# A change to a kernel

A Trainium2 kernel in Tile for eight cores. Each change is traced through the code before it is run; then its result is given, and at the end why.

## The inputs

From the reference program:

~~~python
D_MODEL = 1024
BATCH = 1
SEQ = 512
DEPTH = 1
D_MIX = D_MODEL
D_ATTN = D_MIX // 2
D_LRU = D_MIX - D_ATTN
HEAD_DIM = 64
N_ATTN_HEADS = D_ATTN // HEAD_DIM
N_LRU_BLOCKS = 8
LRU_BLOCK = D_LRU // N_LRU_BLOCKS
CONV_WIDTH = 4
RG_C = 8.0
MOBA_BLOCK = 256
MOBA_TOPK = 3
Q_CHUNK = 32
D_IN = 4 * D_ATTN + 2 * D_LRU
EPS = 1e-6
kernel_name = "hybrid_moba_rglru_adaln"
_drawn_inputs = setup_float32
def setup_float32(seed: int = 0) -> dict:
    key = jax.random.key(0)
    ks = jax.random.split(key, 20)
    f32 = jnp.float32
    L = DEPTH
    nrm = lambda k, shape, s: jax.random.normal(k, shape, f32) * s
    u = jax.random.uniform(ks[13], (L, D_LRU), f32, 0.9, 0.999)
    a0 = u ** (1.0 / RG_C)
    return {
        "x": jax.random.normal(ks[0], (BATCH, SEQ, D_MODEL), f32),
        "c": jax.random.normal(ks[1], (BATCH, D_MODEL), f32),
        "norm_w": 1.0 + nrm(ks[2], (L, D_MODEL), 0.05),
        "ada_w": nrm(ks[3], (L, D_MODEL, 3 * D_MODEL), D_MODEL ** -0.5),
        "ada_b": nrm(ks[4], (L, 3 * D_MODEL), 0.01),
        "w_in": nrm(ks[5], (L, D_MODEL, D_IN), D_MODEL ** -0.5),
        "conv_w": nrm(ks[6], (L, CONV_WIDTH, D_LRU), CONV_WIDTH ** -0.5),
        "conv_b": nrm(ks[7], (L, D_LRU), 0.01),
        "rg_a_w": nrm(ks[8], (L, N_LRU_BLOCKS, LRU_BLOCK, LRU_BLOCK), LRU_BLOCK ** -0.5),
        "rg_a_b": nrm(ks[9], (L, D_LRU), 0.01),
        "rg_x_w": nrm(ks[10], (L, N_LRU_BLOCKS, LRU_BLOCK, LRU_BLOCK), LRU_BLOCK ** -0.5),
        "rg_x_b": nrm(ks[11], (L, D_LRU), 0.01),
        "rg_lambda": jnp.log(a0) - jnp.log1p(-a0),
        "attn_out_norm_w": 1.0 + nrm(ks[14], (L, D_ATTN), 0.05),
        "lru_out_norm_w": 1.0 + nrm(ks[15], (L, D_LRU), 0.05),
        "w_out": nrm(ks[16], (L, D_MIX, D_MODEL), D_MIX ** -0.5),
        "final_norm_w": 1.0 + nrm(ks[17], (D_MODEL,), 0.05),
    }
def setup_float32(seed=0):
    import zlib
    import numpy as np
    out = dict(_drawn_inputs(seed))
    spreads = {}
    factors = {'ada_b': 4.631,
     'conv_b': 8.0,
     'rg_a_b': 59.939,
     'rg_x_b': 23.333,
     'attn_out_norm_w': 3.379,
     'lru_out_norm_w': 3.894}
    for name, (base, spread) in spreads.items():
        noise = np.random.default_rng([zlib.crc32(name.encode()), seed]).standard_normal(out[name].shape)
        drawn = base * np.exp(spread * noise) if base else spread * noise
        out[name] = __import__('jax').numpy.asarray(drawn.astype(out[name].dtype))
    for name, factor in factors.items():
        out[name] = (out[name] * factor).astype(out[name].dtype)
    return out
def setup_inputs():
    return {k: jnp.asarray(v).astype(jnp.bfloat16) for k, v in setup_float32(0).items()}
~~~

## The kernel

This version passes the check below.

~~~python
import numpy as np
import ml_dtypes
from contextlib import ExitStack
from concourse import mybir
import concourse.bass as bass
from concourse.libnrt import PhysicalAddress, get_dma_mask_from_physical, logical_to_physical_core_id
AL = mybir.AluOpType
AF = mybir.ActivationFunctionType
BF = mybir.dt.bfloat16
F32 = mybir.dt.float32
AX = mybir.AxisListType
R8 = ("core_a", "core_b", "hbm")
G = [list(range(8))]
NEG = -1.0e30
EPS = 1e-6
LNEXP = "natural_log_exp_and_others"
def input_shard_spec():
    return {
        "x": (None, R8, None),
        "c": (None, R8),
        "ada_w": (None, R8, None),
        "conv_w": (None, None, R8),
        "conv_b": (None, R8),
        "rg_a_w": (None, R8, None, None),
        "rg_x_w": (None, R8, None, None),
        "rg_a_b": (None, R8),
        "rg_x_b": (None, R8),
        "rg_lambda": (None, R8),
        "attn_out_norm_w": (None, R8),
        "lru_out_norm_w": (None, R8),
    }
def _alibi_rows():
    pos = np.arange(512)
    hi, lo = (pos // 256) * 256.0, pos % 256.0
    one = np.ones(512)
    aug = []
    for h in range(8):
        s = 2.0 ** -(h + 1)
        q = np.stack([one, one, -s * hi, -s * lo])
        k = np.stack([s * hi, s * lo, one, one])
        aug.append(np.stack([q, k], axis=1))
    return np.stack(aug).astype(ml_dtypes.bfloat16)
def _consts():
    p, c = np.arange(128)[:, None], np.arange(128)[None, :]
    mats = [p == c, p // 2 == c // 2, p % 64 == c % 64, p // 64 == c // 64]
    return np.concatenate([m.astype(np.float32) for m in mats], axis=1).astype(ml_dtypes.bfloat16)
def _masks():
    p, c = np.arange(128)[:, None], np.arange(128)[None, :]
    return np.where(c <= p, 0.0, NEG).astype(ml_dtypes.bfloat16)
def kernel(tc, ins, outs):
    nc = tc.nc
    V, S, P, T, Y = nc.vector, nc.scalar, nc.gpsimd, nc.tensor, nc.sync
    out = outs[0]
    aug_d = nc.inline_tensor(_alibi_rows(), name="augtab")
    cst_d = nc.inline_tensor(_consts(), name="csttab")
    msk_d = nc.inline_tensor(_masks(), name="msktab")
    with ExitStack() as es:
        sb = es.enter_context(tc.sbuf_pool(name="sb", bufs=1))
        ps = es.enter_context(tc.psum_pool(name="ps", bufs=1))
        pid = Y.partition_id()
        es.enter_context(tc.manual_schedule())
        def st(shape, dt, name):
            return sb.tile(shape, dt, name=name)
        def pt_(shape, dt, name, tag):
            return ps.tile(shape, dt, name=name, tag=tag)
        xs = st([128, 512], BF, "xs")
        aw = [st([128, 2048], BF, "aw0"), st([128, 1024], BF, "aw2")]
        ccol = st([128, 1], BF, "ccol")
        XL, Q, K, ZA, ZL, VV = range(6)
        seg = {XL: 4, Q: 0, K: 1, ZA: 3, ZL: 5, VV: 2}
        wxl = st([128, 8, 64], BF, "wxl")
        wqq = st([128, 8, 64], BF, "wqq")
        wkk = st([128, 8, 64], BF, "wkk")
        wzz = st([128, 8, 128], BF, "wzz")
        wvv = st([128, 8, 64], BF, "wvv")
        wt = {XL: wxl[:], Q: wqq[:], K: wkk[:], ZA: wzz[:, :, 0:64], ZL: wzz[:, :, 64:128], VV: wvv[:]}
        qkT = st([69, 2, 512], BF, "qkT")
        qT, kT = qkT[:, 0], qkT[:, 1]
        sv0 = st([32, 128], BF, "sv0")
        sv1 = st([6, 128], BF, "sv1")
        sv2 = st([2, 128], BF, "sv2")
        rg = st([128, 192], BF, "rg")
        wo = [st([128, 2, 1024], BF, f"wo{i}") for i in range(4)]
        fnb = st([128, 512], BF, "fnb")
        xr = st([128, 512], BF, "xr")
        cst = st([128, 512], BF, "cst")
        ident, pair, pair64, bones = (cst[:, 128 * i:128 * i + 128] for i in range(4))
        mq = st([128, 128], BF, "mq")
        wz = st([128, 512], BF, "wz")
        e1 = st([128, 8, 16], F32, "e1")
        e2 = st([128, 8, 8], F32, "e2")
        xg = [st([128, 8, 128], BF, f"xg{i}") for i in range(4)]
        yr = st([128, 8, 2, 64], BF, "yr")
        P.dma_start(out=cst[:, 0:256], in_=cst_d[:, 0:256])
        ces = ExitStack()
        cc = ces.enter_context(tc.collective(replica_groups=G, sems=7,
                                             shared_outs=[e1[:], e2[:], yr[:]] + [t[:] for t in xg]))
        wv = ins["w_in"][0].rearrange("(k p) (s h d) -> s h p k d", p=128, s=6, h=8)
        def load_wi(s):
            Y.dma_start(out=wt[s], in_=wv[seg[s]][bass.ds(pid, 1)][0])
        def dup(n):
            return ins[n][0:1, :].unsqueeze(1).to_broadcast([1, 2, 64])
        Y.dma_start(out=xs[:], in_=ins["x"][0].rearrange("t (h f) -> (t h) f", h=2))
        Y.dma_start(out=aw[0][:], in_=ins["ada_w"][0][:, 0:2048])
        for s in (XL, Q):
            load_wi(s)
        S.dma_start(out=ccol[:], in_=ins["c"][0].rearrange("(p o) -> p o", o=1))
        P.dma_start(out=sv0[24:32, :], in_=ins["norm_w"][0].rearrange("(g p) -> g p", p=128))
        S.preload_act_table_set(LNEXP)
        P.dma_start(out=sv0[0:24, :], in_=ins["ada_b"][0].rearrange("(g p) -> g p", p=128))
        P.dma_start(out=sv1[0:2, :], in_=ins["conv_w"][0].rearrange("(a b) d -> a (b d)", a=2))
        P.dma_start(out=rg[0:64, 0:64], in_=ins["rg_a_w"][0, 0])
        P.dma_start(out=rg[0:64, 64:128], in_=ins["rg_x_w"][0, 0])
        P.dma_start(out=sv1[5:6, :].rearrange("o (r d) -> o r d", r=2), in_=dup("rg_lambda"))
        for i, n in enumerate(["conv_b", "rg_a_b", "rg_x_b"]):
            Y.dma_start(out=sv1[2 + i:3 + i, :].rearrange("o (r d) -> o r d", r=2), in_=dup(n))
        V.memset(wz[:], 0.0)
        eps = st([128, 1], F32, "eps")
        V.memset(eps[:], EPS)
        x2 = st([128, 516], BF, "x2")
        V.memset(x2[:, 0:4], 0.0)
        vn = st([128, 4, 65], BF, "vn")
        V.memset(vn[:, :, 64:65], 1.0)
        wps = pt_([128, 512], F32, "wps", "b0")
        def warm(n, cols=512):
            for _ in range(n):
                T.matmul(wps[:, 0:cols], lhsT=wz[:, 0:128], rhs=wz[:, 0:cols], start=True, stop=True)
        warm(5)
        warm(1, 256)
        sq = st([128, 256], BF, "sq")
        sq2 = st([128, 256], BF, "sq2")
        xsb = st([128, 1], BF, "xsb")
        xsb2 = st([128, 1], BF, "xsb2")
        with nc.allow_low_precision(reason="sums of squares in bf16 feed a second accumulation in fp32"):
            V.scalar_tensor_tensor(sq[:], xs[:, 0:256], 1.0, xs[:, 0:256], op0=AL.mult, op1=AL.mult, accum_out=xsb[:, 0:1])
            S.activation(sq2[:], xs[:, 256:512], AF.Square, accum_out=xsb2[:])
        sps = pt_([128, 1], F32, "sps", "b1")
        T.matmul(sps[:], lhsT=pair, rhs=xsb[:], start=True, stop=False)
        T.matmul(sps[:], lhsT=pair, rhs=xsb2[:], start=False, stop=True)
        warm(5, 256)
        t1 = st([128, 1], F32, "t1")
        S.activation(t1[:], ccol[:], AF.Exp, scale=-1.0)
        rx = st([128, 1], F32, "rx")
        S.activation(rx[:], sps[:], AF.Ln, scale=1.0 / 1024, bias=eps[:])
        S.activation(rx[:], rx[:], AF.Exp, scale=-0.5)
        V.tensor_scalar_add(t1[:], t1[:], 1.0)
        V.reciprocal(t1[:], t1[:])
        sc = st([128, 1], BF, "sc")
        V.tensor_mul(sc[:], t1[:], ccol[:])
        mps = pt_([128, 64], F32, "mps", "b3")
        def mod_part(lo, hi):
            for g in range(lo, hi):
                T.matmul(mps[:, g:g + 1], lhsT=aw[0][:, 128 * g:128 * g + 128], rhs=sc[:], start=True, stop=True)
        xh = st([128, 512], BF, "xh")
        V.tensor_scalar_mul(xh[:], xs[:], rx[:])
        xht = [st([128, 2, 64], BF, f"xht{i}") for i in range(4)]
        xtp = [pt_([128, 2, 64, 2], BF, f"xtp{i}", t) for i, t in ((0, "b2"), (1, "b7"))]
        for q in range(4):
            T.transpose(xtp[q // 2][:, q % 2].rearrange("p t h -> p (t h)"), xh[:, 128 * q:128 * q + 128], ident)
        V.tensor_copy(xht[0][:], xtp[0][:, :, :, 0])
        S.copy(xht[1][:], xtp[1][:, :, :, 0])
        V.tensor_copy(xht[2][:], xtp[0][:, :, :, 1])
        S.copy(xht[3][:], xtp[1][:, :, :, 1])
        mod_part(0, 16)
        m1 = st([128, 16], F32, "m1")
        V.tensor_copy(m1[:], mps[:, 0:16])
        def send_x(i):
            return cc.remote_dma_broadcast_einops(xg[i][:], xht[i][:].rearrange("p q t -> p (q t)"),
                                                  remote_sem=cc.sems[1 + i], repeat="R p f -> S p R f")
        i2 = [send_x(0)]
        i1 = cc.remote_dma_broadcast_einops(e1[:], m1[:], remote_sem=cc.sems[0], repeat="R p f -> S p R f")
        i2 += [send_x(i) for i in range(1, 4)]
        cc.wait_inc(cc.sems[0], i1, acquire=[e1[:]])
        for i in range(4):
            cc.wait_inc(cc.sems[1 + i], i2[i], acquire=[xg[i][:]])
        svp = pt_([128, 40], BF, "svp", "b6")
        T.transpose(svp[:, 0:32], sv0[:], ident[0:32, 0:32])
        cv = st([128, 64], F32, "cv")
        V.tensor_copy(cv[:, 0:32], svp[:, 0:32])
        warm(8)
        S.copy(rg[64:128, 0:128], rg[0:64, 0:128])
        for h in range(2):
            P.tensor_copy(rg[64 * h:64 * h + 64, 128:192], ident[64 * h:64 * h + 64, 64 * h:64 * h + 64])
        lB = st([128, 192], BF, "lB")
        lA = st([128, 192], BF, "lA")
        md = st([128, 24], F32, "md")
        V.tensor_reduce(md[:, 0:16], e1[:].rearrange("p r g -> p g r"), axis=AX.X, op=AL.add)
        V.memset(wkk[0:1, 0:1, 0:1], 0.0)
        load_wi(K)
        load_wi(VV)
        Y.dma_start(out=mq[:], in_=msk_d[:, :])
        Y.dma_start(out=cst[:, 256:512], in_=cst_d[:, 256:512])
        Y.dma_start(out=qkT[65:69], in_=aug_d[bass.ds(pid, 1)][0])
        for i, n in enumerate(["attn_out_norm_w", "lru_out_norm_w"]):
            Y.dma_start(out=sv2[i:i + 1, :].rearrange("o (r d) -> o r d", r=2), in_=dup(n))
        load_wi(ZA)
        load_wi(ZL)
        Y.dma_start(out=aw[1][:], in_=ins["ada_w"][0][:, 2048:3072])
        def load_wo(qs):
            for q in qs:
                for h in range(2):
                    Y.dma_start(out=wo[q][64 * h:64 * h + 64],
                                in_=ins["w_out"][0][512 * h + 128 * q:512 * h + 128 * q + 128, :].rearrange("(r d) c -> d r c", d=64))
        load_wo(range(3))
        V.tensor_add(md[:, 0:16], md[:, 0:16], cv[:, 0:16])
        sca = st([128, 8], F32, "sca")
        V.scalar_tensor_tensor(sca[:], md[:, 8:16], 1.0, cv[:, 24:32], op0=AL.add, op1=AL.mult)
        hT = [st([128, 512], BF, f"hT{k}") for k in range(8)]
        def make_h(k, on_act, lo=0, hi=8):
            o = hT[k][:].rearrange("p (r t) -> p r t", r=8)[:, lo:hi]
            i_ = xg[k // 2][:].rearrange("p r (k t) -> p r k t", k=2)[:, lo:hi, k % 2]
            if on_act:
                S.activation(o, i_, AF.Identity, scale=sca[:, k:k + 1], bias=md[:, k:k + 1])
            else:
                V.tensor_scalar(o, i_, sca[:, k:k + 1], md[:, k:k + 1], op0=AL.mult, op1=AL.add)
        for k in (0, 1, 3):
            make_h(k, False)
        make_h(2, True)
        T.transpose(svp[:, 32:38], sv1[:], ident[0:6, 0:6])
        V.tensor_copy(cv[:, 40:46], svp[:, 32:38])
        cvb = st([128, 1], BF, "cvb")
        make_h(5, False)
        make_h(4, True)
        V.tensor_copy(cvb[:], cv[:, 42:43])
        make_h(7, True, 0, 4)
        make_h(6, False)
        make_h(7, False, 4, 8)
        ab = st([128, 1], F32, "ab")
        S.activation(ab[:], cv[:, 45:46], AF.Abs)
        S.activation(ab[:], ab[:], AF.Exp, scale=-1.0)
        S.activation(ab[:], ab[:], AF.Ln, bias=1.0)
        P.tensor_scalar(lB[:], rg[:], cv[:, 40:41], 1.0, op0=AL.mult, op1=AL.mult)
        P.tensor_scalar(lA[:], rg[:], cv[:, 41:42], 1.0, op0=AL.mult, op1=AL.mult)
        pxl = [pt_([128, 256], F32, f"pxl{i}", f"b{i}") for i in range(2)]
        pqq = pt_([128, 256], F32, "pqq", "b2")
        pkk = [pt_([128, 256], F32, f"pkk{i}", t) for i, t in enumerate(("b4", "b3"))]
        gbp = pt_([128, 2], F32, "gbp", "b5")
        def proj(s, k):
            for i in range(2):
                dst = {XL: pxl[i], Q: pqq, K: pkk[i]}[s]
                T.matmul(dst[64 * i:64 * i + 64, :], lhsT=wt[s][:, k], rhs=hT[k][:, 256 * i:256 * i + 256],
                         start=(k == korder[0]), stop=(k == korder[7]))
        korder = (0, 1, 3, 2, 5, 4, 6, 7)
        for n, k in enumerate(korder):
            proj(XL, k)
            if n in (2, 3, 4, 5):
                proj(Q, korder[n - 2])
        for g in range(2):
            for h in range(2):
                T.matmul(gbp[64 * h:64 * h + 64, g:g + 1], lhsT=rg[0:64, 64 * g:64 * g + 64], rhs=cvb[0:64, :],
                         start=True, stop=True)
        for k in korder[4:]:
            proj(Q, k)
        for k in korder:
            proj(K, k)
        mn = st([128, 1], F32, "mn")
        V.tensor_scalar(mn[:], cv[:, 45:46], -1.0, 0.0, op0=AL.mult, op1=AL.max)
        n8 = st([128, 1], F32, "n8")
        V.tensor_copy(x2[0:64, 4:260], pxl[0][0:64, :])
        S.copy(x2[0:64, 260:516], pxl[1][64:128, :])
        V.tensor_copy(x2[64:128, 259:515], pxl[1][64:128, :])
        S.copy(x2[64:128, 3:259], pxl[0][0:64, :])
        V.tensor_add(mn[:], mn[:], ab[:])
        ngb = st([128, 2], F32, "ngb")
        V.scalar_tensor_tensor(ngb[:], gbp[:], -1.0, cv[:, 43:45], op0=AL.mult, op1=AL.subtract)
        ogs = [st([128, n, 512], BF, f"og{n}_{i}") for i, n in enumerate((3, 4))]
        og = [ogs[g][:, k] for g, k in ((0, 0), (0, 1), (0, 2), (1, 0), (1, 1), (1, 2), (1, 3))]
        P.memset(qT[64:65, :], 0.0)
        P.memset(kT[64:65, :], 1.0)
        for t in og[:3]:
            P.memset(t, 0.0)
        vp_ = []
        def proj_v(j):
            if not vp_:
                vp_.append(pt_([128, 4, 64], F32, "vp", "b0"))
            vp = vp_[0]
            for k in range(8):
                T.matmul(vp[:, j], lhsT=hT[k][:, 128 * j:128 * j + 128], rhs=wvv[:, k, :], start=(k == 0), stop=(k == 7))
        gp = [pt_([128, 256], F32, f"gp{g}", t) for g, t in enumerate(("b5", "b6", "b7"))]
        for g in range(3):
            for h in range(2):
                dst = gp[g][64 * h:64 * h + 64, :]
                T.matmul(dst, lhsT=lA[:, 64 * g:64 * g + 64], rhs=x2[:, 256 * h + 3:256 * h + 259], start=True, stop=False)
                T.matmul(dst, lhsT=lB[:, 64 * g:64 * g + 64], rhs=x2[:, 256 * h + 1:256 * h + 257], start=False, stop=True)
        S.activation(qT[0:64, 256:512], pqq[64:128, :], AF.Copy, scale=0.125)
        V.tensor_scalar_mul(qT[0:64, 0:256], pqq[0:64, :], 0.125)
        V.tensor_copy(kT[0:64, 0:256], pkk[0][0:64, :])
        S.copy(kT[0:64, 256:512], pkk[1][64:128, :])
        V.tensor_scalar_mul(n8[:], mn[:], -8.0)
        n16 = st([128, 1], F32, "n16")
        V.tensor_scalar_mul(n16[:], mn[:], -16.0)
        eg = st([128, 2, 256], F32, "eg")
        ix = st([128, 256], F32, "ix")
        V.tensor_scalar_add(ix[:], gp[2][:], cv[:, 42:43])
        S.activation(eg[:, 0], gp[0][:], AF.Exp, scale=-1.0, bias=ngb[:, 0:1])
        S.activation(eg[:, 1], gp[1][:], AF.Exp, scale=-1.0, bias=ngb[:, 1:2])
        S.activation(eg[:], eg[:], AF.Ln, bias=1.0)
        S.activation(eg[:, 0], eg[:, 0], AF.Exp, scale=-1.0)
        S.activation(eg[:, 1], eg[:, 1], AF.Exp, scale=-1.0)
        P.tensor_mul(ix[:], ix[:], eg[:, 1])
        la = st([128, 256], F32, "la")
        na2 = st([128, 256], F32, "na2")
        S.activation(na2[:], eg[:, 0], AF.Exp, scale=n16[:])
        S.activation(la[:], eg[:, 0], AF.Exp, scale=n8[:])
        nm = st([128, 4], BF, "nm")
        rp = pt_([128, 4, 128], F32, "rp", "b3")
        pt = st([128, 4, 4, 128], BF, "pt")
        stags = {3: "b1", 2: "b2", 1: "b4", 0: "b5"}
        ttags = {3: "b6", 2: "b1", 1: "b2", 0: "b4"}
        def score_mm(i):
            n = 128 * (i + 1)
            sp = pt_([128, 512], F32, f"sp{i}", stags[i])[:, 0:n]
            T.matmul(sp, lhsT=qT[:, 128 * i:128 * i + 128], rhs=kT[:, 0:n], start=True, stop=False)
            T.matmul(sp[:, n - 128:n], lhsT=ident, rhs=mq, start=False, stop=True)
            return sp
        def scores(i):
            V.tensor_reduce(nm[:, i:i + 1], score_mm(i), axis=AX.X, op=AL.max, negate=True)
        def maxrow(i):
            T.matmul(rp[:, i], lhsT=nm[:, i:i + 1].to_broadcast([128, 128]), rhs=ident, start=True, stop=True)
        def setrow(i, n=1):
            V.tensor_copy(qT[64:65, 128 * i:128 * (i + n)], rp[64:65, i:i + n].rearrange("p i t -> p (i t)"))
        def scoresT(i):
            tp = pt_([128, 4, 128], F32, f"tp{i}", ttags[i])[:, 0:i + 1]
            for j in range(i + 1):
                T.matmul(tp[:, j], lhsT=kT[:, 128 * j:128 * j + 128], rhs=qT[:, 128 * i:128 * i + 128], start=True, stop=True)
            tps[i] = tp
        tps = {}
        def exps(i):
            S.activation(pt[:, i, 0:i + 1], tps[i], AF.Exp)
            P.affine_select(pt[:, i, i], pt[:, i, i], pattern=[[1, 128]], compare_op=AL.is_ge, fill=0.0, base=0, channel_multiplier=-1)
        l1 = st([128, 256], F32, "l1")
        bb = st([128, 256], F32, "bb")
        hh = st([128, 256], F32, "hh")
        h0 = st([128, 1], F32, "h0")
        hn = st([128, 256], BF, "hn")
        sg = st([128, 512], BF, "sg")
        sl = st([64, 256], BF, "sl")
        pay = st([128, 8, 2, 64], BF, "pay")
        def four(ap):
            return ap.rearrange("p (s t) -> p s t", s=4)
        def proj_z(t, lo, hi):
            for k in range(lo, hi):
                T.matmul(pz[t][:], lhsT=wzz[:, k], rhs=hT[k][:, 256 * t:256 * t + 256], start=(k == 0), stop=(k == 7))
        m2 = st([128, 8], F32, "m2")
        for i in (3, 2):
            scores(i)
        sp10 = [score_mm(i) for i in (1, 0)]
        S.activation(l1[:], na2[:], AF.Ln, scale=float(2.0 ** -23 - 1.0), bias=1.0)
        S.activation(l1[:], l1[:], AF.Exp, scale=0.5)
        proj_v(0)
        proj_v(1)
        maxrow(3)
        setrow(3)
        proj_v(2)
        maxrow(2)
        proj_v(3)
        scoresT(3)
        exps(3)
        V.tensor_reduce(nm[:, 1:2], sp10[0], axis=AX.X, op=AL.max, negate=True)
        setrow(2)
        V.tensor_reduce(nm[:, 0:1], sp10[1], axis=AX.X, op=AL.max, negate=True)
        scoresT(2)
        exps(2)
        for i in (1, 0):
            maxrow(i)
        ms2 = pt_([128, 10], F32, "ms2", "b5")
        T.matmul(ms2[:, 8:10], lhsT=sv2[:], rhs=ident[0:2, 0:2], start=True, stop=True)
        for g in range(8):
            T.matmul(ms2[:, g:g + 1], lhsT=aw[1][:, 128 * g:128 * g + 128], rhs=sc[:], start=True, stop=True)
        V.tensor_copy(vn[:, :, 0:64], vp_[0][:])
        setrow(0, 2)
        pz = [pt_([128, 256], F32, f"pz{t}", t_) for t, t_ in enumerate(("b7", "b0"))]
        proj_z(0, 0, 3)
        for i in (1, 0):
            scoresT(i)
            exps(i)
        V.tensor_mul(bb[:], l1[:], ix[:])
        V.tensor_copy(m2[:], ms2[:, 0:8])
        V.tensor_copy(cv[:, 46:48], ms2[:, 8:10])
        i3 = cc.remote_dma_broadcast_einops(e2[:], m2[:], remote_sem=cc.sems[5], repeat="R p f -> S p R f")
        V.memset(wo[3][0:1, 0, 0:1], 0.0)
        load_wo([3])
        for h in range(2):
            Y.dma_start(out=xr[64 * h:64 * h + 64, :], in_=ins["x"][0][:, 512 * h:512 * h + 512])
            Y.dma_start(out=fnb[64 * h:64 * h + 64, :],
                        in_=ins["final_norm_w"][512 * h:512 * h + 512].unsqueeze(0).to_broadcast([64, 512]))
        V.tensor_tensor_scan(hh[0:64, :], la[0:64, :], bb[0:64, :], 0.0, op0=AL.mult, op1=AL.add)
        for t in og[3:5]:
            P.memset(t, 0.0)
        V.tensor_copy(h0[64:128, :], hh[0:64, 255:256])
        V.tensor_tensor_scan(hh[64:128, :], la[64:128, :], bb[64:128, :], h0[64:128, :], op0=AL.mult, op1=AL.add)
        proj_z(0, 3, 8)
        proj_z(1, 0, 4)
        S.preload_act_table_set("silu_and_others")
        P.tensor_scalar(hn[:], hh[:], cv[:, 47:48], 1.0, op0=AL.mult, op1=AL.mult)
        def lru_sq(h):
            hs = slice(64 * h, 64 * h + 64)
            if h:
                V.tensor_mul(pay[64:128, 4:8, 1], four(hh[hs, :]), four(hh[hs, :]))
            else:
                S.activation(pay[64:128, 0:4, 1], four(hh[hs, :]), AF.Square)
        S.activation(sl[:], pz[0][64:128, :], AF.Silu)
        S.activation(sg[0:64, 0:256], pz[0][0:64, :], AF.Silu)
        wps1 = pt_([128, 512], F32, "wps1", "b2")
        def warm1(n, cols=512):
            for _ in range(n):
                T.matmul(wps1[:, 0:cols], lhsT=wz[:, 0:128], rhs=wz[:, 0:cols], start=True, stop=True)
        yq = st([128, 4, 64], BF, "yq")
        pv = pt_([128, 4, 65], F32, "pv", "b5")
        yt = [pt_([64, 512], BF, f"yt{h}", ("b6", "b1")[h]) for h in range(2)]
        def attn_out(h):
            for i in (2 * h + 1, 2 * h):
                for j in range(i + 1):
                    T.matmul(pv[:, i], lhsT=pt[:, i, j], rhs=vn[:, j], start=(j == 0), stop=(j == i))
        def attn_t(h, b):
            for i in (2 * b + 1, 2 * b):
                T.transpose(yt[h][:, 128 * i:128 * i + 128], yq[:, i], ident)
        attn_out(1)
        attn_out(0)
        proj_z(1, 4, 8)
        S.activation(sg[:, 256:512], pz[1][:], AF.Silu)
        lru_sq(0)
        rc = st([128, 4, 1], F32, "rc")
        V.reciprocal(rc[:], pv[:, :, 64:65])
        for h in (1, 0):
            V.tensor_mul(yq[:, 2 * h:2 * h + 2], pv[:, 2 * h:2 * h + 2, 0:64], rc[:, 2 * h:2 * h + 2].to_broadcast([128, 2, 64]))
        def pay_lru(h):
            (V if h else P).tensor_mul(pay[64:128, 4 * h:4 * h + 4, 0], four(hn[64 * h:64 * h + 64, :]),
                                       four(sg[64:128, 256:512] if h else sl[:]))
        pay_lru(0)
        lru_sq(1)
        og_rest = og[5:]
        sgw = st([64, 512], BF, "sgw")
        V.tensor_scalar_mul(sgw[:, 0:256], sg[0:64, 0:256], cv[0:64, 46:47])
        for b in (1, 0):
            attn_t(0, b)
            attn_t(1, b)
        cc.wait_inc(cc.sems[5], i3, acquire=[e2[:]])
        gm = st([128, 8], F32, "gm")
        gmb = st([128, 8], BF, "gmb")
        V.tensor_reduce(gm[:], e2[:].rearrange("p r g -> p g r"), axis=AX.X, op=AL.add)
        V.tensor_scalar_mul(sgw[:, 256:512], sg[0:64, 256:512], cv[0:64, 46:47])
        pay_lru(1)
        def eight(ap):
            return ap.rearrange("p (s t) -> p s t", s=8)
        S.activation(pay[0:64, :, 1], eight(yt[0][:]), AF.Square)
        V.tensor_mul(pay[0:64, :, 0], eight(yt[1][:]), eight(sgw[:]))
        V.tensor_add(gmb[:], gm[:], cv[:, 16:24])
        warm1(3)
        gtp = pt_([8, 128], BF, "gtp", "b4")
        T.transpose(gtp[:], gmb[:], ident)
        S.preload_act_table_set("abs_reciprocal_sqrt_and_small")
        i1 = cc.remote_dma_broadcast_einops(yr[:].rearrange("p s a t -> p s (a t)"), pay[:].rearrange("p s a t -> p s (a t)"),
                                            remote_sem=cc.sems[6], rearrange="R p S f -> S p R f")
        gts = st([8, 128], BF, "gts")
        V.tensor_copy(gts[:], gtp[:])
        gbb = pt_([128, 4, 128], F32, "gbb", "b7")
        for m in range(8):
            hf = m // 4
            T.matmul(gbb[64 * hf:64 * hf + 64, m % 4], lhsT=ident[0:8, m:m + 1].to_broadcast([8, 64]), rhs=gts[:], start=True, stop=True)
        gb = st([128, 512], BF, "gb")
        S.copy(gb[:], gbb[:].rearrange("p m c -> p (m c)"))
        warm1(2)
        for t in og_rest:
            P.memset(t, 0.0)
        cc.wait_inc(cc.sems[6], i1, acquire=[yr[:]])
        ces.close()
        ssn = pt_([128, 64], F32, "ssn", "b6")
        for r in range(8):
            T.matmul(ssn[:], lhsT=bones, rhs=yr[:, r, 1], start=(r == 0), stop=(r == 7))
        zcol = [slice(0, 160), slice(160, 352), slice(352, 512)]
        za = pt_([128, 160], F32, "za", "b1")
        zb = pt_([128, 160], F32, "zb", "b3")
        zp = [None] + [pt_([128, n], F32, f"zp{n}", t) for n, t in ((192, "b4"), (160, "b5"))]
        yn = st([128, 8, 64], BF, "yn")
        rsb = st([128, 64], BF, "rsb")
        for r in range(8):
            for hf in range(2):
                for b, dst in enumerate((za, zb)):
                    bs = slice(64 * b, 64 * b + 64)
                    T.matmul(dst[64 * hf:64 * hf + 64, :], lhsT=yr[bs, r, 0],
                             rhs=wo[r // 2][bs, r % 2, 512 * hf:512 * hf + 160], start=(r == 0), stop=(r == 7))
        S.activation(rsb[:], ssn[:], AF.Abs_reciprocal_sqrt, scale=1.0 / 512, bias=eps[:])
        for h in range(2):
            V.tensor_mul(yn[:, 4 * h:4 * h + 4], yr[:, 4 * h:4 * h + 4, 0], rsb[:].unsqueeze(1).to_broadcast([128, 4, 64]))
        ssp = pt_([128, 2], F32, "ssp", "b0")
        for hf in range(2):
            T.matmul(ssp[64 * hf:64 * hf + 64, :], lhsT=rsb[:], rhs=ident[:, 0:128:64], start=True, stop=True)
        rs = st([128, 2], F32, "rs")
        S.copy(rs[:], ssp[:])
        for c in (1, 2):
            lo, hi = zcol[c].start, zcol[c].stop
            for r in range(8):
                for hf in range(2):
                    T.matmul(zp[c][64 * hf:64 * hf + 64, :], lhsT=yn[:, r], rhs=wo[r // 2][:, r % 2, 512 * hf + lo:512 * hf + hi],
                             start=(r == 0), stop=(r == 7))
        uL = st([128, 160], F32, "uL")
        u = st([128, 160], BF, "u")
        z1 = st([128, 512], BF, "z1")
        z = st([128, 512], BF, "z")
        zq = st([128, 512], BF, "zq")
        zss = st([128, 3], BF, "zss")
        zf = st([128, 512], BF, "zf")
        def gate_z(c):
            V.tensor_mul(z1[:, zcol[c]], zp[c][:] if c else u[:], gb[:, zcol[c]])
        def add_x(c, e=V):
            e.tensor_add(z[:, zcol[c]], z1[:, zcol[c]], xr[:, zcol[c]])
        S.activation(uL[:], zb[:], AF.Copy, scale=rs[:, 1:2])
        V.scalar_tensor_tensor(u[:], za[:], rs[:, 0:1], uL[:], op0=AL.mult, op1=AL.add)
        gate_z(0)
        gate_z(1)
        add_x(0, P)
        gate_z(2)
        add_x(1)
        add_x(2)
        with nc.allow_low_precision(reason="sums of squares in bf16 feed a second accumulation in fp32"):
            for c in (0, 1):
                S.activation(zq[:, zcol[c]], z[:, zcol[c]], AF.Square, accum_out=zss[:, c:c + 1])
            V.scalar_tensor_tensor(zq[:, zcol[2]], z[:, zcol[2]], 1.0, z[:, zcol[2]], op0=AL.mult, op1=AL.mult,
                                   accum_out=zss[:, 2:3])
        V.tensor_mul(zf[:], z[:], fnb[:])
        zsp = pt_([128, 1], F32, "zsp", "b0")
        for c in (0, 1, 2):
            T.matmul(zsp[:], lhsT=pair64, rhs=zss[:, c:c + 1], start=(c == 0), stop=(c == 2))
        rz = st([128, 1], F32, "rz")
        S.activation(rz[:], zsp[:], AF.Abs_reciprocal_sqrt, scale=1.0 / 1024, bias=eps[:])
        of = st([128, 512], BF, "of")
        V.tensor_scalar_mul(of[:], zf[:], rz[:])
        ov = out[0].rearrange("(r t) (h f) -> r h t f", r=8, h=2)
        Y.dma_start(out=ov[0], in_=of[:])
        with tc.collective(replica_groups=G, shared_outs=og, sems=7) as cc:
            for arm in tc.SwitchCoreId([mybir.EngineType.Pool]):
                rank = arm.logical % 8
                phys = [logical_to_physical_core_id(arm.logical - rank + r, arm.node_id_4) for r in range(8)]
                root = PhysicalAddress.from_phys(phys[0], node_id=arm.node_id_4)
                masks = [get_dma_mask_from_physical(p, phys[0]) for p in phys]
                if rank:
                    cc.remote_dma(og[rank - 1], of[:], remote_sem=cc.sems[rank - 1], pid=root.pnc,
                                  routing_id=root.rid, dma_engine_mask=masks[rank])
                else:
                    cc.wait_entry_barrier(synchronizes=og)
                    for r in range(1, 8):
                        cc.wait_inc(cc.sems[r - 1], bin(masks[r]).count("1"), acquire=[og[r - 1]])
        ow = out[0].rearrange("(r t) (h f) -> h t r f", r=8, h=2)
        for g, lo, hi in ((0, 1, 4), (1, 4, 8)):
            for h in range(2):
                Y.dma_start(out=ow[h, :, lo:hi], in_=ogs[g][64 * h:64 * h + 64])
~~~

## The check

Each version is built for the chip and then run in the instruction-level simulator with its race detector on. The run must end, and the outputs must be finite and agree with the reference within bounds. A version can fail by a data race, a semaphore race, a deadlock, NaN or inf, wrong values, a read of memory that it has not written, or a refusal by the build. The simulator fills memory that was never written with NaN and refuses most reads of bytes that still belong to an earlier tile. Tile gives a tile its slot at its first write; tiles of one tag take their slots in the order in which the code first writes them, while other ready work may be reordered; a deadlock over slots is found when the kernel is built.

## Change 1, to the kernel above

~~~diff
--- before.py
+++ after.py
@@ -263,10 +263,7 @@
         V.tensor_add(mn[:], mn[:], ab[:])
         ngb = st([128, 2], F32, "ngb")
         V.scalar_tensor_tensor(ngb[:], gbp[:], -1.0, cv[:, 43:45], op0=AL.mult, op1=AL.subtract)
-        ogs = [st([128, n, 512], BF, f"og{n}_{i}") for i, n in enumerate((3, 4))]
-        og = [ogs[g][:, k] for g, k in ((0, 0), (0, 1), (0, 2), (1, 0), (1, 1), (1, 2), (1, 3))]
-        P.memset(qT[64:65, :], 0.0)
-        P.memset(kT[64:65, :], 1.0)
+        og = [st([128, 512], BF, f"og{r}")[:] for r in range(1, 8)]
         for t in og[:3]:
             P.memset(t, 0.0)
         vp_ = []
@@ -541,7 +538,7 @@
                     cc.wait_entry_barrier(synchronizes=og)
                     for r in range(1, 8):
                         cc.wait_inc(cc.sems[r - 1], bin(masks[r]).count("1"), acquire=[og[r - 1]])
-        ow = out[0].rearrange("(r t) (h f) -> h t r f", r=8, h=2)
-        for g, lo, hi in ((0, 1, 4), (1, 4, 8)):
-            for h in range(2):
-                Y.dma_start(out=ow[h, :, lo:hi], in_=ogs[g][64 * h:64 * h + 64])
+        for r in (1, 2, 5, 6, 7):
+            Y.dma_start(out=ov[r], in_=og[r - 1])
+        for r in (4, 3):
+            P.dma_start(out=ov[r], in_=og[r - 1])
~~~

### Trace

1. Hunks, in order.
 - Hunk 1a replaces `ogs` (tiles `og3_0` [128,3,512] and `og4_1` [128,4,512]) and the seven views `og` with seven tiles `og1` to `og7`, each [128,512] BF. Each has its own name and so its own tag in pool `sb`.
 - Hunk 1b deletes `P.memset(qT[64:65, :], 0.0)` and `P.memset(kT[64:65, :], 1.0)`, which touch partition 64 of `qkT` [69,2,512].
 - Hunk 2 replaces four stores through `ow` from `ogs[g]` with seven stores through `ov[r]` from `og[r - 1]`: five on Y (r = 1, 2, 5, 6, 7) and two on P (r = 4, 3).

2. Space and shape of the new tiles. Before: 3·1024 + 4·1024 = 7168 bytes per partition. After: 7·1024 = 7168 bytes. There is no growth, and each `og[k]` is still a [128,512] access pattern. Space closes by equality.

3. Is every `og` still initialised under its new name? `for t in og[:3]: P.memset(t, 0.0)` covers indices 0 to 2, `for t in og[3:5]` covers 3 and 4, and `og_rest = og[5:]` covers 5 and 6. That is all seven, each full width. Off the root, no data arrives in `og`, so the stores there read zeros, which are written bytes. No unwritten read arises here.

4. Receive side. `rank` 1 sends to `og[0]` with `cc.sems[0]`; rank 4 sends to `og[3]` with `cc.sems[3]`; rank 7 sends to `og[6]` with `cc.sems[6]`. The root runs `cc.wait_inc(cc.sems[r - 1], bin(masks[r]).count("1"), acquire=[og[r - 1]])` for r = 1 to 7. Sender and waiter agree in index, one semaphore per sender, and `sems=7` is unchanged. `shared_outs=og` and `synchronizes=og` now name seven separate tiles rather than views of two, with the same list length.

5. Stores. `ov = out[0].rearrange("(r t) (h f) -> r h t f", r=8, h=2)` gives `ov[r]` the shape [2,64,512], against a source [128,512] whose partition is 64h + t. `Y.dma_start(out=ov[0], in_=of[:])` has that same pairing, so shapes agree. The list 1, 2, 5, 6, 7, 4, 3 with `ov[0]` covers rows r = 0 to 7 once each, so no two stores overlap in DRAM. The source SBUF pattern steps partitions in dim 0 only.

6. Could a P store run ahead of its data? The arms wait on Pool, with `acquire=[og[r - 1]]` on the wait for each r. The stores for r = 4 and 3 are written after the collective closes and read the acquired tiles. A Pool DMA without cast or transpose is legal on SWDGE. Both sides are BF, provided `out` is, which the existing `ov[0]` store from `of` on Y already requires, because a casting DMA is legal only from GpSimd. No failure appears in this hunk.

7. Now the deleted memsets: who else writes partition 64 of `qkT`? The writers of the tile are:
 - `Y.dma_start(out=qkT[65:69], in_=aug_d[bass.ds(pid, 1)][0])`: partitions 65 to 68.
 - `S.activation(qT[0:64, 256:512], ...)` and `V.tensor_scalar_mul(qT[0:64, 0:256], ...)`: partitions 0 to 63 of `qT`.
 - `V.tensor_copy(kT[0:64, 0:256], ...)` and `S.copy(kT[0:64, 256:512], ...)`: partitions 0 to 63 of `kT`.
 - `setrow`: `V.tensor_copy(qT[64:65, 128 * i:128 * (i + n)], ...)`, partition 64 of `qT` only.
 Nothing writes `kT[64:65]` at all. `qT[64:65]` gets bytes only from `setrow`.

8. Was either memset moved elsewhere? The first hunk header is 263,10 to 263,7, and the second is 541 to 538. The shift of 3 equals the first hunk's net removal, so the code between is unchanged, and the code before line 263 is unshifted with no hunk. The two lines are gone.

9. First reader. `for i in (3, 2): scores(i)` calls `score_mm(3)`: n = 512, `T.matmul(sp, lhsT=qT[:, 384:512], rhs=kT[:, 0:512], start=True, stop=False)`. `qT[:]` and `kT[:]` span all 69 partitions, so the contraction includes partition 64. `qT[64, 384:512]` is not yet written, because `setrow(3)` comes later and itself needs `rp` from `maxrow(3)`, which needs `nm[:, 3:4]` from this very matmul. `kT[64, 0:512]` is never written. Both operands therefore read unwritten bytes.

10. Could a schedule or an overlay supply those bytes? Tile `qkT` has its own name in `sb` with `bufs=1`, so no named sibling fills its slot. The dependency cycle in step 9 excludes `setrow(3)` running first. The second trip, `score_mm(2)`, reads `qT[64, 256:384]` and `kT[64, 0:384]`, again unwritten. The middle use, `scoresT(3)`, has `qT` row 64 filled by `setrow(3)` but still reads `kT[64]`. The last, `scoresT(0)`, reads `kT[64, 0:128]`, still unwritten.

11. Consequence in value. Row 64 carries the negated row maximum times 1.0, so `kT[64]` had to be 1.0. With the fill, NaN times NaN enters every element of `sp3`, the max in `nm` and all later exponentials. The NaN is a result of the unwritten read and comes after it.

12. Weighing. The output rework in hunks 1a and 2 keeps bytes, semaphores and coverage matched. The deletion makes the first score matmul read partition 64 of `qT` and `kT` before anything has written it, on every core and schedule. That read is met before any output and before the NaN it would spread. The forecast is failure by a read of never-written memory, with NaN as the alternative name for the same fault.

Verdict before the run: it reads memory that it has not written, or goes out of bounds (chance of passing: 2 in 100).

### Result

The version read memory that it had not written, or went out of bounds.

~~~text
concourse.bass_interp.WorkerFailure: Worker process crashed during simulation: 1 (exit code 1), 2 (exit code 1), 3 (exit code 1), 4 (exit code 1), 5 (exit code 1), 6 (exit code 1), 7 (exit code 1), 8 (exit code 1)
Worker 1 raised RuntimeError: Attempt to read data for sbuf tensor qkT_113 (id: 15) accessed memory that's partially uninitialized
(The other workers' errors are in this exception's `raised`, and on stderr.)
~~~

## Trying a fix

Steps 7 and 9 of the trace found this fault. The message names `qkT_113`, the tile `qkT` whose partition 64 lost both memsets, and says "partially uninitialized", as its other 68 partitions are written. Both lines must return before `score_mm(3)`; their old place does that.

~~~diff
--- before.py
+++ after.py
@@ -265,4 +265,6 @@
         V.scalar_tensor_tensor(ngb[:], gbp[:], -1.0, cv[:, 43:45], op0=AL.mult, op1=AL.subtract)
         og = [st([128, 512], BF, f"og{r}")[:] for r in range(1, 8)]
+        P.memset(qT[64:65, :], 0.0)
+        P.memset(kT[64:65, :], 1.0)
         for t in og[:3]:
             P.memset(t, 0.0)
~~~

The two memsets write partition 64 of `qT` and `kT` before the first score matmul, and `setrow` later overwrites `qT` only, so the read closes. The seven tiles still take 7168 bytes per partition. The risk left is what the first fault hid: the seven separate stores, two of them issued from Pool after the collective. Their rows, shapes and acquired tiles match, so a pass is likely. Chance of passing: 88 in 100.

The patched version passed the check.

The run confirms that the two memsets, back in their old place, close the read; the seven tiles and seven stores passed with them, though neither hunk was run alone, and the patched version was not run on a chip. The patch cures the fault rather than quieting the check. It gives up only the deletion of those two lines; the output rework stays whole.

## Why change 1 failed

The rule is the one the check states, and it holds for these matmul operands: a read must touch only bytes that have been written. A matmul operand that spans all 69 partitions reads every one of them. Before the change the two memsets protected these reads: 1.0 in row 64 of `kT` is the factor that carries the negated row maximum into `scoresT`, and 0.0 in row 64 of `qT` adds nothing to the first scores.

A chip could be harmed too, depending on the bytes left there (not run). The Trainium skill's TensorE page has a matmul compute `lhsT.T @ rhs`, so whatever bytes lie in partition 64 enter every score.

The trace in hindsight. Steps 7 and 9 decided it: the list of writers of partition 64, then the first full-height read. Step 6 has a false reason: "The arms wait on Pool". `cc.wait_inc` there executes nothing and holds no engine; the stores for r = 4 and 3 wait because they read buffers named in `acquire=[og[r - 1]]`, so the safety found there stands. The recounts hold: 3·1024 + 4·1024 = 7168 bytes on both sides, the shift of 3, rows 0 to 7 stored once each. Step 11's NaN spread is not shown by the run, which stopped at the read. The patched version passed with the seven tiles and stores unchanged, which settles doubts about them for this check only.

To carry over. When a change to one group of buffers also drops memsets beside it, list every other writer of the bytes that those memsets wrote, and check that each byte is written before its first read.
